# A change to a kernel

A Trainium2 kernel in raw Bass. Each change is traced through the code before it is run; then its result is given, and at the end why.

## The inputs

From the reference program:

~~~python
D_MODEL = 2048
BATCH = 1
SEQ = 256
DEPTH = 1
RET_HEADS = 8
RET_QK_DIM = 128
RET_V_DIM = 256
RET_QK_WIDTH = RET_HEADS * RET_QK_DIM
RET_V_WIDTH = RET_HEADS * RET_V_DIM
RET_CHUNK = 128
ROPE_BASE = 10000.0
S5_GROUP = 16
S5_WIDTH = D_MODEL // 2
S5_GROUPS = S5_WIDTH // S5_GROUP
S5_STATE = 64
DT_MIN = 1e-3
DT_MAX = 1e-1
D_FF = -(-8 * D_MODEL // (3 * 256)) * 256
NORM_EPS = 1e-6
GN_EPS = 1e-5
IN_SIZES = (RET_QK_WIDTH, RET_QK_WIDTH, RET_V_WIDTH, RET_V_WIDTH, S5_WIDTH, D_MODEL, D_MODEL)
IN_WIDTH = sum(IN_SIZES)
IN_SPLITS = tuple(int(s) for s in np.cumsum(IN_SIZES)[:-1])
BRANCH_WIDTH = D_MODEL // 2
N_BRANCH = 3
ATTN_HEAD_DIM = 128
ATTN_HEADS = BRANCH_WIDTH // ATTN_HEAD_DIM
ATTN_WIDTH = ATTN_HEADS * ATTN_HEAD_DIM
MOBA_BLOCK = 256
MOBA_TOPK = 3
QUERY_CHUNK = 64
GLA_HEADS = 4
GLA_VAL_DIM = BRANCH_WIDTH // GLA_HEADS
GLA_KEY_DIM = GLA_VAL_DIM // 2
GLA_KEY_WIDTH = GLA_HEADS * GLA_KEY_DIM
GLA_VAL_WIDTH = GLA_HEADS * GLA_VAL_DIM
CONV_K = 3
def setup_inputs(seed=0):
    out = dict(first_inputs(seed))
    for name, value in second_inputs(seed + 1).items():
        if name != "x":
            out[name + "_2"] = value
    return out
def setup_inputs(seed=0):
    import zlib
    import numpy as np
    out = dict(_drawn_inputs(seed))
    spreads = {}
    factors = {'ssm_a_re': 64.0,
     'norm1_w_2': 3.236,
     'gla_b_2': 8.0,
     'gla_norm_w_2': 40.344,
     'norm2_w_2': 16.528,
     'final_norm_w_2': 8.537}
    for name, (base, spread) in spreads.items():
        noise = np.random.default_rng([zlib.crc32(name.encode()), seed]).standard_normal(out[name].shape)
        drawn = base * np.exp(spread * noise) if base else spread * noise
        out[name] = __import__('jax').numpy.asarray(drawn.astype(out[name].dtype))
    for name, factor in factors.items():
        out[name] = (out[name] * factor).astype(out[name].dtype)
    return out
~~~

## The kernel

This version passes the check below. Parts that the changes do not touch are left out, as marked.

~~~python
from contextlib import ExitStack
import concourse.bass as bass
from concourse import mybir
F32 = mybir.dt.float32
F32R = mybir.dt.float32r
I32 = mybir.dt.int32
ALU = mybir.AluOpType
ACT = mybir.ActivationFunctionType
AX_X = mybir.AxisListType.X
P = 128
T = 256
D = 2048
KT = D // P
HALF = 1024 // P
FF = 5632 // P
HEADS = 8
GLA_HEADS = 4
V_DIM = 256
RANK = 16
# ... lines 20 to 36 left out
    def __init__(self, iters, blocks, outs, summed=False, beside=1):
        self.iters, self.blocks, self.outs, self.summed, self.beside = iters, blocks, outs, summed, beside
        self.opens = False
        self.tiles = [n for kind, n in blocks if kind == W]
        self.asides = len(blocks) - len(self.tiles)
# ... lines 42 to 60 left out
    ph = {
        "ada": Phase(8, [w] * 4, 0, summed=True),
        "u": Phase(2, [w] * 4 + [a] * 2, 4, beside=2),
        "heads": Phase(4, [w, w, w, a, w, w, a, w, w, w, a, w, w, a, w, w, a], 12),
        "ret": Phase(4, [w] * 8, 8),
        "glu": Phase(4, [w, w, a] * 4, 12, beside=2),
# ... lines 67 to 80 left out
        ph[name].opens = True
# ... lines 82 to 93 left out
class Own:
    def __init__(self, eng, sem):
        self.eng, self.sem, self.base, self.per, self.g, self.k, self.shift = eng, sem, 0, 0, 0, 0, 0
    def enter(self, per, g, first=0):
        self.per, self.k = per, 0
        self.g, self.shift = (0, 0) if isinstance(g, int) else (g, first * per)
    def leave(self, times=1):
        assert self.k == self.per, f"{self.k} own steps, {self.per} were stated"
        self.base += self.per * times
        self.per = self.g = self.k = self.shift = 0
# ... lines 104 to 107 left out
    def step(self, ins):
        self.eng.wait_ge(self.sem, self.mark(ins))
        if not self.per:
            self.leave_straight()
    def leave_straight(self):
        self.base, self.k = self.base + self.k, 0
def program(nc, dram, out):
    ph = schedule()
    with ExitStack() as ctx:
        def sb(stack, name, shape, dt=F32):
            return stack.enter_context(nc.sbuf_tensor(name, shape, dt))
# ... lines 119 to 144 left out
        with ExitStack() as block1:
            c_act = sb(block1, "c_act", [P, D])
            with ExitStack() as mixer:
                rope = sb(mixer, "rope_sb", [P, 2, T])
                lag = sb(mixer, "lag_sb", [P, T])
                log_g = sb(mixer, "log_g_sb", [P, HEADS])
                with ExitStack() as shared:
                    sb(shared, "ret_first", [P, HEADS - 2, 2, 2 * T])
                    aside_r = sb(shared, "aside_r", [P, D])
                with ExitStack() as shared:
                    ret = sb(shared, "ret_split", [P, HEADS, 2, 2 * T], F32R)
                merged = sb(mixer, "merged_split", [P, KT, 2 * T], F32R)
                with ExitStack() as shared:
                    sb(shared, "y_ssm_first", [P, HALF // 2, 2 * T])
                    aside_y = sb(shared, "aside_y", [P, D])
                y_ssm = sb(mixer, "y_ssm_split", [P, HALF, 2 * T], F32R)
                with ExitStack() as shared:
                    aside_u = sb(shared, "aside_u", [P, D])
# ... lines 163 to 166 left out
                with ExitStack() as shared:
                    aside_s = sb(shared, "aside_s", [P, D])
# ... lines 169 to 172 left out
                s5_x = [sb(mixer, f"s5_x{i}", [P, 2, T]) for i in range(2)]
                s5_y = sb(mixer, "s5_y", [P, T])
# ... lines 175 to 183 stand in the diff
                    scores = sb(retention, "scores", [P, 384])
                    o_t = sb(retention, "o_t", [P, 2, T])
                    std = sb(retention, "std", [P, T])
                with ExitStack() as after:
                    m_ret = sb(after, "m_ret", [P, KT, T])
                    gate = sb(after, "gate", [P, T])
                    val_a = sb(after, "val_a", [P, T])
                    val_b = sb(after, "val_b", [P, T])
                with ExitStack() as before:
                    c_tanh_half = sb(before, "c_tanh_half", [P, D])
                    s5_t = sb(before, "s5_t", [P, 12, S5_TILES])
                with ExitStack() as after:
                    y1 = sb(after, "y1", [P, KT, T])
            with ExitStack() as ffn:
                with ExitStack() as shared:
                    sb(shared, "ffn1_first", [P, FF - 8, 2 * T])
                    aside_f = [sb(shared, f"aside_f{k}", [P, D]) for k in range(2)]
# ... lines 201 to 204 left out
        with ExitStack() as block2:
            with ExitStack() as mixer:
                o_att = sb(mixer, "o_att_split", [P, HEADS, 2 * T], F32R)
                o_gla = sb(mixer, "o_gla_split", [P, GLA_HEADS, 2, 2 * T], F32R)
                with ExitStack() as early:
                    ago = sb(early, "ago_sb", [P, 2, T])
                    slopes = sb(early, "slopes_sb", [P, HEADS])
                    causal = sb(early, "causal_sb", [P, 2, P], I32)
                    carry = sb(early, "carry_sb", [P, T])
                    gla_up = sb(early, "gla_up_sb", [RANK, 512])
                    gla_b = sb(early, "gla_b_sb", [P, GLA_HEADS])
                    gla_norm = sb(early, "gla_norm_sb", [P, 2])
                    gla_ad = sb(early, "gla_ad", [RANK, T])
                    ex = sb(early, "ex", [P, 2, T])
                    pre = sb(early, "pre", [P, 2, T])
# ... lines 220 to 225 stand in the diff
                    log_a = sb(early, "log_a", [P, GLA_HEADS, T])
                    a_in = sb(early, "a_in", [P, GLA_HEADS, T])
                    a_out = sb(early, "a_out", [P, GLA_HEADS, T])
                    a_end = sb(early, "a_end", [P, GLA_HEADS, T])
# ... lines 230 to 243 stand in the diff
                    gr_t = sb(early, "gr_t", [P, 2, T])
                    gr_act = sb(early, "gr_act", [P, 2, T])
# ... lines 246 to 251 left out
                    state = [sb(early, f"state{i}", [P, T]) for i in range(3)]
                    go = sb(early, "go", [P, 2, T])
# ... lines 254 to 259 stand in the diff
                        cb = sb(conv, "conv_b", [P, T])
                        cc = sb(conv, "conv_c", [P, T])
                        cu = sb(conv, "conv_u", [P, T])
                        cp = sb(conv, "conv_p", [P, T + 2])
                        cy = sb(conv, "conv_y", [P, T])
# ... lines 265 to 267 left out
            with ExitStack() as ffn:
# ... lines 269 to 302 left out
        gr_tanh, gs_tanh, gb_tanh, mm_done, mm_hi, mm_split = (
            sem(n) for n in ("gr_tanh", "gs_tanh", "gb_tanh", "mm_done", "mm_hi", "mm_split"))
        m_done = sem("m_done")
# ... lines 306 to 317 left out
        def opening(g):
            return isinstance(g, int) and g == 0
        def bodies(eng, p, first=0, last=0):
            for g in range(first):
                yield g
            if p.iters - last == first + 1:
                yield first
            elif p.iters - last > first:
                with eng.Fori(first, p.iters - last) as g:
                    yield g
            for g in range(p.iters - last, p.iters):
                yield g
# ... lines 330 to 332 left out
        S5_TAIL = [m - len(ph["ret"].tiles) for m in S5_Y if m >= len(ph["ret"].tiles)]
# ... lines 334 to 341 left out
        ret_flat = ret[:].rearrange("p h j c -> p (h j) c")
# ... lines 343 to 374 left out
        def _(pe):
            mm = nc.tensor.matmul
            def product(p, g, o, pieces):
                count = p.out_count(g, o)
                dst = acc[o % 2]
                if not isinstance(count, int) or count > 2:
                    pe.wait_ge(evac_done, count - 2)
                for i, (m, t0, n, moving, k0) in enumerate(pieces):
                    whole, s = p.tiles_of(m), m % SLOTS
                    if t0 == 0:
                        pe.wait_ge(lo_done, p.weight_count(g, m))
                    for t in range(n):
                        end = i == len(pieces) - 1 and t == n - 1
                        mm(dst[:], hi[s][:, t0 + t, :], moving[:, k0 + t, :], start=i == 0 and t == 0, stop=False,
                           skip_group_check=True)
                        ins = mm(dst[:, T:], lo[s][:, t0 + t, :], moving[:, k0 + t, 0:T], start=False, stop=end,
                                 skip_group_check=True)
                    if t0 + n == whole:
                        ins.then_inc(slot_free[s], 1)
                    elif i == len(pieces) - 1:
                        ins.then_inc(part_done, 1)
# ... lines 396 to 416 left out
            def s5_steps(name, g, m, tail=False):
# ... lines 418 to 446 left out
            def ret_scores(g, i, n):
                pe.wait_ge(evac_done, ph["heads"].out_count(g, 6 * i - 3))
                for s in range(2):
                    for j in range(2):
                        ins = nc.tensor.transpose(p_turn[:, s * T + j * P:s * T + (j + 1) * P],
                                                  v_t[:, j, s * P:(s + 1) * P], ident[:])
                ins.then_inc(R["turned"], 1)
                pe.wait_ge(R["rope"], n)
                mm(p_score[:, 0:T], qk_rot[:, 1, 0:P], qk_rot[:, 0, :], start=True, stop=True)
                mm(p_score[:, T:T + P], qk_rot[:, 1, P:T], qk_rot[:, 0, P:T], start=True, stop=True).then_inc(R["scored"], 1)
# ... lines 457 to 472 left out
            steps = [ret_scores, ret_values, ret_mean, ret_var]
            p = ph["heads"]
            pe.wait_ge(s5_trig, 1)
            for g in bodies(pe, p, first=1):
                for m in range(12):
                    i, r = divmod(m, 6)
                    product(p, g, m, [(m, 0, 16, h, 0)])
# ... lines 480 to 500 stand in the diff
            def full_width(p, pieces, stage):
                for g in bodies(pe, p):
                    for o in range(4):
                        product(p, g, o, pieces(o))
# ... lines 505 to 512 left out
            def hidden(p, ready=None):
                if ready is not None:
                    opening_pair(p, ready)
                for g in bodies(pe, p, first=ready is not None):
                    for m in range(2 if ready is not None and opening(g) else 0, 8):
                        product(p, g, m, [(m, 0, 16, h, 0)])
# ... lines 519 to 523 left out
            def att_scores(g, i, n, par):
                pe.wait_ge(evac_done, ph["att"].out_count(g, 3 * i - 1))
                for s in range(2):
                    ins = nc.tensor.transpose(p_turn[:, s * P:(s + 1) * P], att_v[par][:, s * P:(s + 1) * P], ident[:])
                ins.then_inc(A["turned"], 1)
                for s in range(2):
                    ins = mm(p_score[:, s * T:(s + 1) * T], att_q[par][:, s * P:(s + 1) * P], att_k[par][:],
# ... lines 531 to 542 left out
            def gate_down():
                pe.wait_ge(B0["lo"], 1)
                for k in range(KT):
                    mm(p_score[0:RANK, :], wa_hi[:, k, :], h[:, k, :], start=k == 0, stop=False, skip_group_check=True)
                    ins = mm(p_score[0:RANK, T:], wa_lo[:, k, :], h[:, k, 0:T], start=False, stop=k == KT - 1,
                             skip_group_check=True)
                ins.then_inc(B0["down"], 1)
            def gate_up():
                pe.wait_ge(B0["ad"], 1)
                for n in range(GLA_HEADS):
# ... lines 553 to 555 left out
            steps = [att_scores, att_turn, att_values]
            p = ph["att"]
            opening_pair(p, 2 * KT)
            for g in bodies(pe, p, first=1):
                for m in range(12):
                    i, r = divmod(m, 3)
                    if not (opening(g) and m < 2):
                        product(p, g, m, [(m, 0, 16, h, 0)])
                    if not (opening(g) and i == 0):
                        steps[r](g, i, 4 * g + i, (i + 1) % 2)
                    elif r == 0:
# ... lines 567 to 574 stand in the diff
                    for j in range(2):
                        nc.tensor.transpose(p_turn[:, s * T + j * P:s * T + (j + 1) * P],
                                            gv_t[:, j, s * P:(s + 1) * P], ident[:])
# ... lines 578 to 605 left out
            steps = {0: gla_scores, 1: gla_states, 3: gla_values, 4: gla_var}
            p = ph["gla"]
            for g in bodies(pe, p, first=1):
# ... lines 609 to 623 stand in the diff
            pe.wait_ge(cv_split, HALF)
            for g in bodies(pe, p):
                for i in range(2):
                    for c in range(2):
                        product(p, g, 5 * i + c, [(4 * i + c, 0, 16, h, 0)])
                    product(p, g, 5 * i + 2, [(4 * i + 2, 0, 8, o_att, 0)])
                    product(p, g, 5 * i + 3, [(4 * i + 2, 8, 8, gla_flat, 0)])
                    product(p, g, 5 * i + 4, [(4 * i + 3, 0, 8, y_conv, 0)])
# ... lines 632 to 637 left out
        def _(act):
# ... lines 639 to 645 left out
            def half_out(p, g, o, m, part=None):
# ... lines 647 to 652 left out
                if not isinstance(count, int) or count > 2:
# ... lines 654 to 660 left out
            def ada_aside(name, g, i, tile):
# ... lines 662 to 666 left out
                run(mod[:, one(tile)], ada_sum[:, 5:6], ACT.Identity, bias=b_ada[:, one(tile)], scale=0.5).then_inc(mod_done, 1)
# ... lines 668 to 672 left out
            def std_of(stage):
# ... lines 674 to 677 left out
                run(rstd[:], p_norm[:, 0:T], ACT.Sqrt, bias=eps[:, 0:1], scale=1.0 / D).then_inc(std_done, 1)
# ... lines 679 to 693 left out
            def start():
# ... lines 695 to 699 left out
                run(c_tanh_half[:], c_act[:], ACT.Tanh, scale=0.5).then_inc(c_tanh, 1)
# ... lines 701 to 717 left out
            def s5_steps(name, g, m, early, tail=False, end=False):
# ... lines 719 to 733 left out
                if not tail and m in S5_Z:
# ... lines 735 to 742 left out
                    run(s5_x[i % 2][:, 1, :], p_z[:, 0:T], COPY, scale=now[:, 34:35]).then_inc(x_half, 1)
                if (S5_TILES // HALF - 1) in [i for i, _ in s5_due(name, g, m)]:
# ... lines 745 to 749 left out
                    run(s5_g[:], s5_g[:], ACT.Tanh, scale=GELU_IN).then_inc(s5_tanh, 1)
                    act.wait_ge(s5_m, n)
                    run(y_ssm[:, ut, 0:T], s5_y[:], COPY, scale=0.5).then_inc(s5_hi, 1)
            def ret_step(r, g, i, n):
                if r == 0:
                    evacuated(ph["heads"], g, 6 * i - 1)
                    run(g_act[:], g_t[:], ACT.Tanh, scale=0.5).then_inc(R["tanh"], 1)
                    act.wait_ge(R["turned"], n)
                    run(v_n[:].rearrange("p s v -> p (s v)"), p_turn[:], COPY).then_inc(R["v_n"], 1)
                elif r == 1:
                    act.wait_ge(R["summed"], n)
                    run(o_t[:].rearrange("p j t -> p (j t)"), p_o[:], COPY).then_inc(R["o"], 1)
                elif r == 2:
                    act.wait_ge(R["dev"], n)
                    run(qk_sin[:], o_t[:], ACT.Square).then_inc(R["sq"], 1)
                elif r == 4:
                    act.wait_ge(R["var"], n)
                    run(std[:], p_norm[:, T:], ACT.Sqrt, bias=eps[:, 1:2], scale=1.0 / V_DIM).then_inc(R["std"], 1)
                elif r == 5:
                    act.wait_ge(R["out"], n)
                    run(ret[:, 2 * g + i - 1, :, 0:T], o_t[:], COPY, scale=0.5).then_inc(R["hi"], 1)
# ... lines 771 to 777 left out
            p = ph["heads"]
            for g in bodies(act, p, first=1):
                own.enter(4, g, first=1)
                for m in range(12):
                    i, r = divmod(m, 6)
                    ahead(p, g, m)
                    s5_steps("heads", g, m, early=True)
                    half_out(p, g, m, m)
                    if not (opening(g) and i == 0):
                        ret_step(r, g, i, 2 * g + i)
                    if r == 3:
                        n = 2 * g + i
                        if not (opening(g) and i == 0):
                            act.wait_ge(R["masked"], n)
                        run(scores[:, 0:T], lag[:], ACT.Exp, scale=log_g[:, one(n)])
# ... lines 793 to 810 stand in the diff
                s5_steps("ret", p.iters, m - 1, early=True, tail=True)
                s5_steps("ret", p.iters, m, early=False, tail=True)
            p = ph["glu"]
            for g in bodies(act, p):
                for i in range(4):
# ... lines 816 to 820 left out
                    run(gate[:], gate[:], ACT.Tanh, scale=0.5).then_inc(gs_tanh, 1)
# ... lines 822 to 825 left out
                    run(val_b[:], val_b[:], ACT.Tanh, scale=0.5).then_inc(gb_tanh, 1)
# ... lines 827 to 829 left out
                    run(merged[:, 4 * g + i, 0:T], val_a[:], COPY, scale=0.5).then_inc(mm_hi, 1)
            def down(p, stage, y, blocks, updates=None):
                for g in bodies(act, p, last=updates == 3):
                    end = updates == 3 and isinstance(g, int)
                    for m in range(4 * blocks):
                        ahead(p, g, m, end)
# ... lines 836 to 842 stand in the diff
                            else:
                                act.wait_ge(y_done, 4 * g + (16 * updates + o + 1))
                            square_of(stage, y[:, 4 * g + o, :], 4 * g + o, o % 2)
            def ffn(p, pair0, dst, first, a, t):
                for g in bodies(act, p, first=p.opens):
                    for i in range(4):
# ... lines 849 to 851 left out
                        if p.asides and i % 2:
                            ada_aside("ffa", g, i, 4 * g + (5 * KT + i))
                        evacuated(p, g, 2 * i)
                        run(t[i % 2][:], a[i % 2][:], ACT.Tanh, scale=0.5).then_inc(f_tanh, 1)
                        half_out(p, g, 2 * i + 1, 2 * i + 1)
                        act.wait_ge(f_done, 4 * g + (pair0 + i + 1))
                        run(dst[:, 4 * g + (first + i), 0:T], a[i % 2][:], COPY, scale=0.5).then_inc(f_hi, 1)
# ... lines 859 to 868 left out
            for dst, name in ((wa_raw, "gla_down"), (ago, "ago"), (slopes, "slopes"), (causal, "chunk_causal"),
# ... lines 870 to 879 left out
            run(wa_hi[:], wa_raw[:], COPY).then_inc(B0["hi"], 1)
            def gate_half():
                act.wait_ge(B0["down"], 1)
                run(gla_ad[:], p_score[0:RANK, T:], COPY).then_inc(B0["half"], 1)
            def gate_decays():
# ... lines 885 to 894 left out
                run(a_out[:], log_a[:], ACT.Exp, scale=-1.0 / GLA_TAU)
                for n in range(GLA_HEADS):
                    for c in range(GLA_CHUNKS):
                        at = slice(64 * c, 64 * c + 64)
                        ins = run(a_end[:, n, at], log_a[:, n, at], ACT.Exp, bias=a_last[:, n, c:c + 1], scale=-1.0 / GLA_TAU)
                ins.then_inc(B0["decays"], 1)
            def att_step(r, g, i, n):
                if r == 0:
                    act.wait_ge(A["turned"], n)
                    run(av_n[:].rearrange("p s v -> p (s v)"), p_turn[:, 0:T], COPY).then_inc(A["v_n"], 1)
                    act.wait_ge(A["max"], n)
                    for s in range(2):
                        ins = run(ex[:, s, :], pre[:, s, :], ACT.Exp, bias=sm[:, 1, s:s + 1], scale=QK_SCALE,
                                  accum_out=sm[:, 2, s:s + 1])
                    ins.then_inc(A["exp"], 1)
                elif r == 1:
                    act.wait_ge(A["p_turned"], n)
                    run(ex_t[:], p_z[:, 0:T + P], COPY).then_inc(A["p_t"], 1)
                else:
                    act.wait_ge(A["summed"], n)
                    run(o_att[:, 4 * g + i - 1, 0:T], p_o[:, 0:T], COPY).then_inc(A["hi"], 1)
            p = ph["att"]
            for g in bodies(act, p, first=1):
                for m in range(12):
# ... lines 919 to 921 left out
                    if not (opening(g) and i == 0):
                        att_step(r, g, i, 4 * g + i)
                    elif r == 0:
# ... lines 925 to 932 stand in the diff
                    run(gr_act[:], gr_t[:], ACT.Tanh, scale=0.5).then_inc(B["tanh"], 1)
                    act.wait_ge(B["turned"], n)
# ... lines 935 to 938 left out
                elif r == 1:
                    act.wait_ge(B["kv"], n)
                    run(state[0][:], p_y[:, 0:T], COPY).then_inc(B["s1"], 1)
                elif r == 3:
# ... lines 943 to 945 left out
                elif r == 4:
                    act.wait_ge(B["var"], n)
                    run(go_std[:], p_norm[:, 0:T], ACT.Sqrt, bias=eps[:, 0:1], scale=1.0 / V_DIM).then_inc(B["std"], 1)
                elif r == 5:
                    act.wait_ge(B["out"], n)
                    for j in range(2):
                        ins = run(o_gla[:, 2 * g + i - 1, j, 0:T], go[:, j, :], COPY, scale=gla_norm[:, j:j + 1])
                    ins.then_inc(B["hi"], 1)
            p = ph["gla"]
            for g in bodies(act, p, first=1):
                for m in range(12):
                    i, r = divmod(m, 6)
                    ahead(p, g, m)
# ... lines 959 to 971 stand in the diff
            p = ph["mrg0"]
            for g in bodies(act, p):
                for m in range(4):
# ... lines 975 to 977 left out
                    run(t0[:, 4 * g + m, :], mg[m % 2][:], ACT.Tanh, scale=0.5).then_inc(t0_done, 1)
            p = ph["mix"]
            for g in bodies(act, p):
                for i in range(2):
# ... lines 982 to 985 left out
                    run(mg[0][:], mg[0][:], ACT.Tanh, scale=0.5)
# ... lines 987 to 989 left out
                    run(mg[1][:], mg[1][:], ACT.Tanh, scale=0.5).then_inc(mt_done, 1)
# ... lines 991 to 995 left out
                    run(mixed[:, 2 * g + i, 0:T], br[0][:], COPY, scale=0.5).then_inc(mx_hi, 1)
# ... lines 997 to 1005 left out
        def _(dve):
# ... lines 1007 to 1017 left out
            def evac(p, g, o, dst, own_use=False):
                count = p.out_count(g, o)
                dve.wait_ge(half_done, count)
                tt(dst, acc[o % 2][:, 0:T], half[o % 2][:], ADD).then_inc(evac_done, 1)
                if own_use:
                    dve.wait_ge(evac_done, count)
# ... lines 1024 to 1033 left out
            def gated(i, n, t0):
                own.step(tt(gain[:, i, :], mod[:, t0:t0 + KT], gains[:, n, :], MUL))
# ... lines 1036 to 1156 left out
            def s5_steps(name, g, m, tail=False):
# ... lines 1158 to 1180 left out
            def ret_before(r, g, i, n):
                if r == 2:
                    dve.wait_ge(R["mean"], n)
                    stt(o_t[:], pair(p_norm[:, 0:T]), -1.0 / V_DIM, o_t[:], MUL, ADD).then_inc(R["dev"], 1)
                elif r == 5:
                    dve.wait_ge(R["std"], n)
                    own.step(v.reciprocal(std[:], std[:]))
                    own.step(tt(o_t[:], o_t[:], pair(std[:]), MUL))
                    tt(o_t[:], o_t[:], g_act[:], MUL).then_inc(R["out"], 1)
            def ret_after(r, g, i, n):
                if r == 0:
                    dve.wait_ge(R["scored"], n)
                    dve.wait_ge(R["decay"], n)
                    stt(scores[:], p_score[:, 0:384], QK_SCALE, scores[:], MUL, MUL).then_inc(R["masked"], 1)
                    dve.wait_ge(R["tanh"], n)
                    stt(g_act[:], g_act[:], 1.0, g_t[:], ADD, MUL)
                elif r == 5:
                    dve.wait_ge(R["hi"], n)
                    done = ret[:, 2 * g + i - 1, :, :]
                    stt(done[:, :, T:], o_t[:], 0.5, done[:, :, 0:T], MUL, SUB).then_inc(R["done"], 1)
# ... lines 1201 to 1207 left out
            p = ph["heads"]
            for g in bodies(dve, p, first=1):
                prev = [not opening(g), True]
                own.enter(2 + len(ADA_AT) + 4 * 3 + 1 + 2 * sum(prev), g, first=1)
                for m in range(12):
                    i, r = divmod(m, 6)
                    n = 2 * g + i
                    s5_last("heads", g, m)
                    if m in ADA_AT:
                        a = ADA_AT.index(m)
                        ada_aside("heads", g, a, 5 * g + (2 * KT + 4 + a))
                    ahead(p, g, m)
                    if prev[i]:
                        ret_before(r, g, i, n)
                    dst = (qk[:, 0, :], qk[:, 1, :], v_t[:, 0, :], v_t[:, 1, :], g_t[:, 0, :], g_t[:, 1, :])[r]
                    if r == 2 and prev[i]:
                        dve.wait_ge(R["turned"], n)
                    evac(p, g, m, dst, own_use=r == 1)
                    if r == 1:
                        rotate()
                    if prev[i]:
# ... lines 1229 to 1257 stand in the diff
                for i in range(4):
                    d = 4 * g + i
                    if i == 0:
                        ahead(p, g, 0)
                    evac(p, g, 3 * i, gate[:])
                    ahead(p, g, 2 * i + 1)
                    evac(p, g, 3 * i + 1, val_a[:])
                    evac(p, g, 3 * i + 2, val_b[:], own_use=True)
                    dve.wait_ge(gb_tanh, d + 1)
                    own.step(stt(val_b[:], val_b[:], 1.0, val_a[:], ADD, MUL))
                    own.step(stt(gate[:], gate[:], 1.0, val_b[:], ADD, MUL))
                    stt(val_a[:], gate[:], 0.5, m_ret[:, d, :], MUL, ADD).then_inc(mm_done, 1)
# ... lines 1270 to 1272 left out
                    stt(merged[:, d, T:], val_a[:], 0.5, merged[:, d, 0:T], MUL, SUB).then_inc(mm_split, 1)
                own.leave(p.iters)
            p = ph["out1"]
            for g in bodies(dve, p):
                own.enter(1, g)
                for o in range(4):
                    ahead(p, g, o)
                    evac(p, g, o, y1[:, 4 * g + o, :])
                    if o == 0:
                        ada_aside("out1", g, 0, 2 * g + (4 * KT + 8))
                own.leave(p.iters)
# ... lines 1284 to 1323 left out
            tt(wa_lo[:], wa_raw[:], wa_hi[:], SUB).then_inc(B0["lo"], 1)
            v.tensor_scalar(gla_norm[:], gla_norm[:], 0.5, None, MUL).then_inc(B0["norm"], 1)
            def gate_sum():
                dve.wait_ge(B0["half"], 1)
                tt(gla_ad[:], p_score[0:RANK, 0:T], gla_ad[:], ADD).then_inc(B0["ad"], 1)
# ... lines 1329 to 1338 left out
            def att_before(r, g, i, n):
                if r == 1:
                    dve.wait_ge(A["exp"], n)
                    own.step(v.reciprocal(sm[:, 3, :], sm[:, 2, :]))
                    for s in range(2):
                        ins = v.tensor_scalar(ex[:, s, :], ex[:, s, :], sm[:, 3, s:s + 1], None, MUL)
                    ins.then_inc(A["p"], 1)
            def att_after(r, g, i, n):
                if r == 0:
                    dve.wait_ge(A["scored"], n)
                    slope = slopes[:, one(4 * g + i - 1)]
                    own.step(stt(pre[:].rearrange("p s t -> p (s t)"), ago[:].rearrange("p s t -> p (s t)"), slope, p_score[:],
                                 MUL, ADD))
                    own.step(v.tensor_reduce(sm[:, 0, :], pre[:], AX_X, ALU.max))
                    v.tensor_scalar(sm[:, 1, :], sm[:, 0, :], -QK_SCALE, None, MUL).then_inc(A["max"], 1)
                elif r == 2:
                    dve.wait_ge(A["hi"], n)
                    done = o_att[:, 4 * g + i - 1, :]
                    tt(done[:, T:], p_o[:, 0:T], done[:, 0:T], SUB).then_inc(A["done"], 1)
            p = ph["att"]
            for g in bodies(dve, p, first=1):
                peeled = opening(g)
                own.enter(3 * (3 if peeled else 4) + 2 * peeled, g, first=1)
                for m in range(12):
                    i, r = divmod(m, 3)
                    prev = not (peeled and i == 0)
                    if prev:
                        att_before(r, g, i, 4 * g + i)
                    ahead(p, g, m)
                    evac(p, g, m, (att_q, att_k, att_v)[r][i % 2][:])
                    if prev:
                        att_after(r, g, i, 4 * g + i)
                    elif r == 0:
                        gate_sum()
# ... lines 1373 to 1381 stand in the diff
            def gla_before(r, g, i, n):
                if r == 5:
                    dve.wait_ge(B["std"], n)
                    own.step(v.reciprocal(go_rstd[:], go_std[:]))
                    own.step(tt(go[:], go[:], pair(go_rstd[:]), MUL))
                    tt(go[:], go[:], gr_act[:], MUL).then_inc(B["out"], 1)
            def gla_after(r, g, i, n):
                head = 2 * g + i - 1
                if r == 0:
                    dve.wait_ge(B["tanh"], n)
                    stt(gr_act[:], gr_act[:], 1.0, gr_t[:], ADD, MUL)
                    dve.wait_ge(B["scored"], n)
                    v.copy_predicated(intra[:].rearrange("p s t -> p (s t)"), causal[:].rearrange("p s t -> p (s t)"),
                                      p_score[:, 0:T]).then_inc(B["intra"], 1)
                elif r == 1:
                    dve.wait_ge(B["s1"], n)
                    own.step(stt(state[1][:], state[0][:], a_in[:, head, 127:128], p_y[:, T:], MUL, ADD))
                    stt(state[2][:], state[1][:], a_in[:, head, 191:192], p_z[:, T:], MUL, ADD).then_inc(B["states"], 1)
                elif r == 5:
                    dve.wait_ge(B["hi"], n)
                    for j in range(2):
                        done = o_gla[:, head, j, :]
                        ins = stt(done[:, T:], go[:, j, :], gla_norm[:, j:j + 1], done[:, 0:T], MUL, SUB)
                    ins.then_inc(B["done"], 1)
# ... lines 1406 to 1416 stand in the diff
                            dve.wait_ge(B["turned"], n)
                    dst = (gq[:], gk[:], gv_t[:, 0, :], gv_t[:, 1, :], gr_t[:, 0, :], gr_t[:, 1, :])[r]
                    evac(p, g, m, dst, own_use=r == 1)
                    if r == 1:
                        stt(q_in[i][:], gq[:], QK_SCALE, a_in[:, n, :], MUL, MUL)
                        tt(k_in[:], gk[:], a_out[:, n, :], MUL)
# ... lines 1423 to 1440 stand in the diff
                        own.step(v.tensor_scalar(cy[:], cp[:, 2:], conv_w[:, ct, 2:3], None, MUL))
                        own.step(stt(cy[:], cp[:, 1:T + 1], conv_w[:, ct, 1:2], cy[:], MUL, ADD))
                        own.step(stt(cy[:], cp[:, 0:T], conv_w[:, ct, 0:1], cy[:], MUL, ADD))
# ... lines 1444 to 1450 stand in the diff
                    ahead(p, g, m)
                    if not (opening(g) and m < 2):
                        dve.wait_ge(t0_done, 4 * g + (m - 1))
                    evac(p, g, m, mg[m % 2][:])
            p = ph["mix"]
            dve.wait_ge(t0_done, KT)
            for g in bodies(dve, p):
                own.enter(2 * 2, g)
                for i in range(2):
                    d = 2 * g + i
                    for r in range(5):
                        if r in (0, 1, 2, 4):
                            ahead(p, g, 4 * i + min(r, 3))
                        evac(p, g, 5 * i + r, (mg + br)[r][:], own_use=r == 4)
# ... lines 1465 to 1473 left out
                own.leave(p.iters)
            def into_residual(name, y, updates, blocks, last=0):
                p = ph[name]
                for g in bodies(dve, p, last=last):
                    for m in range(4 * blocks):
                        ahead(p, g, m, last and isinstance(g, int))
# ... lines 1480 to 1495 left out
        def _(pool):
# ... lines 1497 to 1520 left out
            with pool.Fori(0, S5_TILES // 2) as g:
                own.enter(2 * (3 * len(levels) - 1), g)
# ... lines 1523 to 1542 left out
                own.leave(S5_TILES // 2)
            for g in bodies(pool, ph["glu"]):
                for i in range(4):
                    ada_aside("glu", g, i)
# ... lines 1547 to 1553 stand in the diff
                for i in (1, 3):
                    ada_aside("ffa", g, i)
            for stage in (3, 5, 6):
                sum_squares(stage)
def weight_tiles(w, col):
    return w[:, col:col + P].reshape(-1, P, P).transpose(1, 0, 2)
def columns(v):
    return v.reshape(-1, P).T
def layouts(i):
    import numpy as np
    ph = schedule()
    a = {k: np.asarray(v) for k, v in i.items()}
    out = {}
    def put(name, blocks):
        p = ph[name]
        flat = np.empty((p.iters, p.words), np.float32)
        it = iter(blocks)
        for g in range(p.iters):
            for off, (kind, n) in zip(p.offsets, p.blocks):
                flat[g, off:off + n * P * P] = next(ada if kind == ADA or p.summed else it).reshape(-1)
        assert next(it, None) is None
        out["w_" + name] = flat
    ada = iter(a["w_ada"][0].T.reshape(96, P, D))
    w_in, w2 = a["w_in"][0], a["w_in_2"][0]
    Q, K, V, G, U, GR, GS = 0, 1024, 2048, 4096, 6144, 7168, 9216
    put("ada", iter(()))
# ... lines 1580 to 1586 stand in the diff
    put("out1", (weight_tiles(a["w_out"][0], P * d) for d in range(KT)))
    ff = a["w_ffn_in"][0]
    pair1 = lambda f: (weight_tiles(ff, P * f), weight_tiles(ff, FF * P + P * f))
    put("ffa", (t for f in range(KT) for t in pair1(f)))
    put("ffb", (t for f in range(KT, FF) for t in pair1(f)))
    def down(w):
        for d in range(KT):
            t = weight_tiles(w, P * d)
# ... lines 1595 to 1597 left out
    put("down1", down(a["w_ffn_out"][0]))
    A3, QG, KG, VG, RG, AD, BG, CG, UC, MG = 0, 3072, 3584, 4096, 5120, 6144, 6160, 7184, 8208, 9232
    put("att", (weight_tiles(w2, A3 + 1024 * r + P * h) for h in range(HEADS) for r in range(3)))
    put("gla", (weight_tiles(w2, c) for h in range(GLA_HEADS)
                for c in (QG + P * h, KG + P * h, VG + 2 * P * h, VG + 2 * P * h + P, RG + 2 * P * h, RG + 2 * P * h + P)))
    put("conv", (weight_tiles(w2, c + P * t) for t in range(HALF) for c in (CG, UC, BG)))
    put("mrg0", (weight_tiles(w2, MG + P * d) for d in range(KT)))
    def mix():
        ba, bg, bc = a["w_br_attn_2"][0], a["w_br_gla_2"][0], a["w_br_conv_2"][0]
        for d in range(KT):
            yield weight_tiles(w2, MG + D + P * d)
            yield weight_tiles(w2, MG + 2 * D + P * d)
            yield np.concatenate([weight_tiles(ba, P * d), weight_tiles(bg, P * d)], 1)
            yield weight_tiles(bc, P * d)
    put("mix", mix())
    put("out2", (weight_tiles(a["w_out_2"][0], P * d) for d in range(KT)))
    put("ff2", (t for f in range(FF) for t in (weight_tiles(a["w_ffn_gate_2"][0], P * f), weight_tiles(a["w_ffn_up_2"][0], P * f))))
    put("down2", down(a["w_ffn_down_2"][0]))
# ... lines 1616 to 1668 left out
~~~

## The check

Each version is built for the chip and then run in the instruction-level simulator with its race detector on. The run must end, and the outputs must be finite and agree with the reference within bounds. A version can fail by a data race, a semaphore race, a deadlock, NaN or inf, wrong values, a read of memory that it has not written, or a refusal by the build. The simulator fills memory that was never written with NaN and refuses most reads of bytes that still belong to an earlier tile.

## Change 1, to the kernel above

~~~diff
--- before.py
+++ after.py
@@ -175,9 +175,9 @@
                 s5_g = sb(mixer, "s5_g", [P, T])
                 with ExitStack() as retention:
                     qk = sb(retention, "qk", [P, 2, T])
+                    v_t = sb(retention, "v_t", [P, 2, T])
                     qk_sin = sb(retention, "qk_sin", [P, 2, T])
                     qk_rot = sb(retention, "qk_rot", [P, 2, T])
-                    v_t = sb(retention, "v_t", [P, 2, T])
                     v_n = sb(retention, "v_n", [P, 2, T])
                     g_t = sb(retention, "g_t", [P, 2, T])
                     g_act = sb(retention, "g_act", [P, 2, T])
@@ -220,6 +220,11 @@
                     ex_t = sb(early, "ex_t", [P, 384])
                     av_n = sb(early, "av_n", [P, 2, P])
                     sm = sb(early, "sm", [P, 4, 2])
+                    with ExitStack() as first:
+                        with ExitStack() as shared:
+                            wa_raw = sb(shared, "wa_raw", [P, KT, RANK])
+                        wa_lo = sb(first, "wa_lo", [P, KT, RANK], F32R)
+                        wa_hi = sb(first, "wa_hi", [P, KT, RANK], F32R)
                     a_last = sb(early, "a_last", [P, GLA_HEADS, GLA_CHUNKS])
                 y_conv = sb(mixer, "y_conv_split", [P, HALF, 2 * T], F32R)
                 with ExitStack() as early:
@@ -230,14 +235,6 @@
                 t0 = sb(mixer, "merge0", [P, KT, T])
                 conv_w = sb(mixer, "conv_w_sb", [P, HALF, 3])
                 with ExitStack() as early:
-                    att_q = [sb(early, f"att_q{i}", [P, T]) for i in range(2)]
-                    att_k = [sb(early, f"att_k{i}", [P, T]) for i in range(2)]
-                    att_v = [sb(early, f"att_v{i}", [P, T]) for i in range(2)]
-                    with ExitStack() as first:
-                        with ExitStack() as shared:
-                            wa_raw = sb(shared, "wa_raw", [P, KT, RANK])
-                        wa_lo = sb(first, "wa_lo", [P, KT, RANK], F32R)
-                        wa_hi = sb(first, "wa_hi", [P, KT, RANK], F32R)
                     gq = sb(early, "gq", [P, T])
                     gk = sb(early, "gk", [P, T])
                     gv_t = sb(early, "gv_t", [P, 2, T])
@@ -254,6 +251,9 @@
                     go_sq = sb(early, "go_sq", [P, 2, T])
                     go_std = sb(early, "go_std", [P, T])
                     go_rstd = sb(early, "go_rstd", [P, T])
+                    att_q = [sb(early, f"att_q{i}", [P, T]) for i in range(2)]
+                    att_k = [sb(early, f"att_k{i}", [P, T]) for i in range(2)]
+                    att_v = [sb(early, f"att_v{i}", [P, T]) for i in range(2)]
                 with ExitStack() as late:
                     mixed = sb(late, "mixed_split", [P, KT, 2 * T], F32R)
                     with ExitStack() as conv:
@@ -480,21 +480,23 @@
                     if r < 4 and not (opening(g) and m < 6):
                         steps[r](g, i, 2 * g + i)
                     s5_steps("heads", g, m)
-            for step in steps:
-                step(p.iters, 0, HEADS)
+            ret_scores(p.iters, 0, HEADS)
             p = ph["ret"]
             for g in bodies(pe, p, first=1):
                 for m in range(8):
-                    if m % 2:
+                    if m == 4:
                         pe.wait_ge(R["done"], HEADS)
-                    product(p, g, m, [(m, 0, 16, ret_flat if m % 2 else h, 0)])
+                    product(p, g, m, [(m, 0, 16, ret_flat if m >= 4 else h, 0)])
+                    if opening(g) and m < 3:
+                        steps[m + 1](ph["heads"].iters, 0, HEADS)
                     s5_steps("ret", g, m)
-            for m in S5_TAIL:
-                s5_steps("ret", p.iters, m, tail=True)
             p = ph["glu"]
-            for g in bodies(pe, p):
+            for g in bodies(pe, p, first=1):
                 for i in range(4):
                     product(p, g, 3 * i, [(2 * i, 0, 16, h, 0)])
+                    if opening(g) and i == 0:
+                        for m in S5_TAIL:
+                            s5_steps("ret", ph["ret"].iters, m, tail=True)
                     pe.wait_ge(s5_done, HALF)
                     for c in range(2):
                         product(p, g, 3 * i + 1 + c, [(2 * i + 1, 8 * c, 8, y_ssm, 0)])
@@ -567,8 +569,7 @@
                         gate_down()
                     elif r == 1:
                         gate_up()
-            for step in steps:
-                step(p.iters, 0, HEADS, 1)
+            att_rest = steps
             def gla_scores(g, i, n, par):
                 pe.wait_ge(evac_done, ph["gla"].out_count(g, 6 * i - 3))
                 for s in range(2):
@@ -609,15 +610,21 @@
                 for m in range(12):
                     i, r = divmod(m, 6)
                     product(p, g, m, [(m, 0, 16, h, 0)])
-                    if r in steps and not (opening(g) and i == 0):
+                    if opening(g) and i == 0:
+                        if r < 3:
+                            att_rest[r](ph["att"].iters, 0, HEADS, 1)
+                    elif r in steps:
                         steps[r](g, i, 2 * g + i, (i + 1) % 2)
-            for step in steps.values():
-                step(p.iters, 0, GLA_HEADS, 1)
-            for name in ("conv", "mrg0"):
-                p = ph[name]
-                for g in bodies(pe, p):
-                    for m in range(p.outs):
-                        product(p, g, m, [(m, 0, 16, h, 0)])
+            p = ph["conv"]
+            for g in bodies(pe, p, first=1):
+                for m in range(12):
+                    product(p, g, m, [(m, 0, 16, h, 0)])
+                    if opening(g) and m in steps:
+                        steps[m](ph["gla"].iters, 0, GLA_HEADS, 1)
+            p = ph["mrg0"]
+            for g in bodies(pe, p):
+                for m in range(4):
+                    product(p, g, m, [(m, 0, 16, h, 0)])
             p = ph["mix"]
             pe.wait_ge(A["done"], HEADS)
             pe.wait_ge(B["done"], GLA_HEADS)
@@ -793,18 +800,22 @@
                         run(scores[:, T:], lag[:, 0:P], ACT.Exp, scale=log_g[:, one(n)]).then_inc(R["decay"], 1)
                     s5_steps("heads", g, m, early=False)
                 own.leave(1 if isinstance(g, int) else p.iters - 1)
-            for r in range(6):
-                ret_step(r, p.iters, 0, HEADS)
+            ret_step(0, p.iters, 0, HEADS)
             p = ph["ret"]
             for g in bodies(act, p, first=1, last=1):
                 own.enter(4, g, first=1)
                 for m in range(8):
                     ahead(p, g, m)
                     s5_steps("ret", g, m, early=True, end=isinstance(g, int) and g > 0)
-                    if m % 2:
+                    if 1 <= m <= 4:
                         evacuated(p, g, m - 1)
-                        run(gate[:], gate[:], ACT.Tanh, scale=0.5).then_inc(gr_tanh, 1)
+                        gate_r = m_ret[:, 4 * g + m - 1, :]
+                        run(gate_r, gate_r, ACT.Tanh, scale=0.5).then_inc(gr_tanh, 1)
+                    if opening(g) and m == 3:
+                        ret_step(5, ph["heads"].iters, 0, HEADS)
                     half_out(p, g, m, m)
+                    if opening(g) and m < 3:
+                        ret_step((1, 2, 4)[m], ph["heads"].iters, 0, HEADS)
                     s5_steps("ret", g, m, early=False)
                 own.leave(1 if isinstance(g, int) else p.iters - 2)
             for m in S5_TAIL:
@@ -836,7 +847,7 @@
                         if m % blocks == blocks - 1:
                             o = m // blocks
                             half_out(p, g, o, m)
-                            if p.asides and o == 3:
+                            if p.asides and o == 2:
                                 ada_aside("out1", g, 1, 2 * g + (4 * KT + 9))
                             if updates is None:
                                 evacuated(p, g, o)
@@ -925,8 +936,6 @@
                         gate_half()
                     elif r == 1:
                         gate_decays()
-            for r in range(3):
-                att_step(r, p.iters, 0, HEADS)
             def gla_step(r, g, i, n):
                 if r == 0:
                     evacuated(ph["gla"], g, 6 * i - 1)
@@ -959,13 +968,15 @@
                     half_out(p, g, m, m)
                     if not (opening(g) and i == 0):
                         gla_step(r, g, i, 2 * g + i)
-            for r in range(6):
-                gla_step(r, p.iters, 0, GLA_HEADS)
+                    elif r < 3:
+                        att_step(r, ph["att"].iters, 0, HEADS)
             p = ph["conv"]
-            for g in bodies(act, p):
+            for g in bodies(act, p, first=1):
                 for m in range(12):
                     ahead(p, g, m)
                     half_out(p, g, m, m)
+                    if opening(g) and m < 6:
+                        gla_step(m, ph["gla"].iters, 0, GLA_HEADS)
                     if m % 3 == 2:
                         act.wait_ge(cv_done, 4 * g + (m // 3 + 1))
                         run(y_conv[:, 4 * g + m // 3, 0:T], cy[:], COPY).then_inc(cv_hi, 1)
@@ -1229,29 +1240,33 @@
                         ret_after(r, g, i, n)
                     s5_steps("heads", g, m)
                 own.leave(1 if isinstance(g, int) else p.iters - 1)
-            for r in range(6):
-                ret_before(r, p.iters, 0, HEADS)
-                ret_after(r, p.iters, 0, HEADS)
-            gated(1, 1, 2 * KT)
+            ret_after(0, p.iters, 0, HEADS)
+            last_head = (ph["heads"].iters, 0, HEADS)
             p = ph["ret"]
             for g in bodies(dve, p, first=1):
-                own.enter(4 * 2 + (3 if opening(g) else 4 + 1), g, first=1)
+                own.enter(4 * 2 + (3 + 2 if opening(g) else 4 + 1), g, first=1)
                 for m in range(8):
-                    d = 4 * g + m // 2
                     s5_last("ret", g, m)
                     ahead(p, g, m)
-                    if m % 2:
+                    if opening(g) and m == 1:
+                        ret_before(2, *last_head)
+                    if opening(g) and m == 3:
+                        ret_before(5, *last_head)
+                        ret_after(5, *last_head)
+                    if m < 4:
+                        evac(p, g, m, m_ret[:, 4 * g + m, :])
+                    else:
+                        d = 4 * g + (m - 4)
                         evac(p, g, m, val_a[:], own_use=True)
                         dve.wait_ge(gr_tanh, d + 1)
-                        stt(m_ret[:, d, :], gate[:], 1.0, val_a[:], ADD, MUL).then_inc(m_done, 1)
+                        stt(m_ret[:, d, :], m_ret[:, d, :], 1.0, val_a[:], ADD, MUL).then_inc(m_done, 1)
                         dve.wait_ge(m_done, d + 1)
-                    else:
-                        evac(p, g, m, gate[:])
                     s5_steps("ret", g, m)
                 own.leave(1 if isinstance(g, int) else p.iters - 1)
             for m in S5_TAIL:
                 s5_last("ret", p.iters, m - 1)
                 s5_steps("ret", p.iters, m, tail=True)
+            gated(1, 1, 2 * KT)
             p = ph["glu"]
             for g in bodies(dve, p):
                 own.enter(4 * 2, g)
@@ -1373,9 +1388,6 @@
                     elif r == 1:
                         gate_log()
                 own.leave(1 if peeled else p.iters - 1)
-            for r in range(3):
-                att_before(r, p.iters, 0, HEADS)
-                att_after(r, p.iters, 0, HEADS)
             dve.wait_ge(B0["decays"], 1)
             v.memset(k_dec_n[:], 0.0)
             v.memset(intra[:], 0.0).then_inc(B0["zero"], 1)
@@ -1406,11 +1418,13 @@
             p = ph["gla"]
             for g in bodies(dve, p, first=1):
                 prev = [not opening(g), True]
-                own.enter(3 * sum(prev), g, first=1)
+                own.enter(3 * sum(prev) + 3 * opening(g), g, first=1)
                 for m in range(12):
                     i, r = divmod(m, 6)
                     n = 2 * g + i
                     ahead(p, g, m)
+                    if not prev[i] and r < 3:
+                        att_before(r, ph["att"].iters, 0, HEADS)
                     if prev[i]:
                         gla_before(r, g, i, n)
                         if r == 2:
@@ -1423,18 +1437,21 @@
                         tt(k_dec[:], gk[:], a_end[:, n, :], MUL).then_inc(B["qk"], 1)
                     if prev[i]:
                         gla_after(r, g, i, n)
+                    elif r < 3:
+                        att_after(r, ph["att"].iters, 0, HEADS)
                 own.leave(1 if isinstance(g, int) else p.iters - 1)
-            for r in range(6):
-                gla_before(r, p.iters, 0, GLA_HEADS)
-                gla_after(r, p.iters, 0, GLA_HEADS)
             own.step(v.memset(cp[:, 0:2], 0.0))
             p = ph["conv"]
-            for g in bodies(dve, p):
-                own.enter(4 * 4, g)
+            for g in bodies(dve, p, first=1):
+                own.enter(4 * 4 + 3 * opening(g), g, first=1)
                 for m in range(12):
                     ct, r = 4 * g + m // 3, m % 3
                     ahead(p, g, m)
+                    if opening(g) and m < 6:
+                        gla_before(m, ph["gla"].iters, 0, GLA_HEADS)
                     evac(p, g, m, (cc, cu, cb)[r][:], own_use=r > 0)
+                    if opening(g) and m < 6:
+                        gla_after(m, ph["gla"].iters, 0, GLA_HEADS)
                     if r == 1:
                         own.step(tt(cp[:, 2:], cc[:], cu[:], MUL))
                     elif r == 2:
@@ -1444,7 +1461,7 @@
                         tt(cy[:], cy[:], cb[:], MUL).then_inc(cv_done, 1)
                         dve.wait_ge(cv_hi, ct + 1)
                         tt(y_conv[:, ct, T:], cy[:], y_conv[:, ct, 0:T], SUB).then_inc(cv_split, 1)
-                own.leave(p.iters)
+                own.leave(1 if isinstance(g, int) else p.iters - 1)
             p = ph["mrg0"]
             for g in bodies(dve, p, first=1):
                 for m in range(4):
@@ -1547,7 +1564,7 @@
             clear_sum(1)
             for g in bodies(pool, ph["out1"]):
                 for o in range(4):
-                    if o == 3:
+                    if o == 2:
                         ada_aside("out1", g, 1)
                     add_square(4 * g + (KT + o + 1), o % 2)
             for g in bodies(pool, ph["ffa"]):
@@ -1580,7 +1597,8 @@
     put("u", (weight_tiles(w_in, U + P * t) for t in range(HALF)))
     put("heads", (weight_tiles(w_in, c) for h in range(HEADS)
                   for c in (Q + P * h, K + P * h, V + 2 * P * h, V + 2 * P * h + P, G + 2 * P * h, G + 2 * P * h + P)))
-    put("ret", (t for d in range(KT) for t in (weight_tiles(w_in, GR + P * d), weight_tiles(a["w_ret_out"][0], P * d))))
+    put("ret", (weight_tiles(w, c + P * d) for g in range(4) for w, c in ((w_in, GR), (a["w_ret_out"][0], 0))
+                for d in range(4 * g, 4 * g + 4)))
     glu = a["w_s5_glu"][0]
     put("glu", (t for d in range(KT) for t in (weight_tiles(w_in, GS + P * d),
                                                np.concatenate([weight_tiles(glu, P * d), weight_tiles(glu, D + P * d)], 1))))
~~~

### Trace

1. Hunks in order.
 - `v_t` moves directly behind `qk`.
 - The `wa_*` tiles move in front of `a_last`; `att_q/k/v` move behind `go_rstd`.
 - PE: the last retention head's steps after `ret_scores` go into `ret` g=0. The `ret` tile order becomes four gates, then four outputs. The S5 tail goes behind glu's first product. The attention tail goes into `gla` g=0 and the GLA tail into `conv` g=0.
 - ACT and DVE take matching moves, with new `own.enter` counts. `gate` is replaced by `m_ret` in place, and `gated(1,...)` moves later.
 - The `out1` aside moves from o==3 to o==2 on ACT and Pool.
 - `put("ret")` is reordered.

2. Retention layout, in KiB per partition from the region's start: qk 0-2, v_t 2-4, qk_sin 4-6, qk_rot 6-8, v_n 8-10, g_t 10-12, g_act 12-14, scores 14-15.5, o_t 15.5-17.5, std 17.5-18.5. Overlaid on it: m_ret 0-16, gate 16-17, val_a 17-18, val_b 18-19. At g=0, m=0..3 DVE writes `m_ret[:, 0..3]`, bytes 0-4 KiB, which are qk and v_t. Can PE still be transposing v_t? DVE ran `ret_after(0, ...)` first, which waits `R["scored"]` at 8. That increment follows the transposes on PE, and matmuls complete in program order. The score matmul waited `R["rope"]`, so qk was already consumed. This closes, and it explains the move of v_t: in its old place qk_sin lay under tiles 2 and 3 while ACT's Square still wrote it.

3. Does `val_a` at m=4 hit o_t or std? DVE at m=3 runs `ret_before(5)` (waits std) and `ret_after(5)` (waits `R["hi"]`, ACT's last read of o_t). The reads at m=3 are DVE's own; the last of them increments `R["done"]`, PE waits for that before product 4, and the m=4 evacuation waits for half 4, which follows product 4. Tiles 4-7 over qk_sin and qk_rot come at g=1. The std wait implies var, so PE is past both. This closes.

4. Can the retention tail deadlock? PE: product 0, values, product 1, mean, product 2, var, product 3, wait done. ACT: half 0, o; tanh tile 0, half 1, square; tanh tile 1, half 2, std; tanh tile 2, hi, half 3. DVE: evac 0; at m=1 `ahead`, dev, evac 1; evac 2; at m=3 out, wait hi, split, evac 3. `R["mean"]` needs product 1, whose `evac_done` demand is count-2, already met. `R["out"]` needs std from ACT m=2, and hi stands before half 3 while DVE waits for hi before evac 3. Every wait points backwards. Could ACT's early S5 step at m=3 need DVE's later S5 step? It stood before half 3 in the old order too, and DVE's S5 step stands after evac 3, which needs half 3, so it cannot. This closes.

5. Gate values: ACT at m=1..4 waits for evac m-1 and applies tanh to tile 4g+m-1 in place. DVE at m=4..7 waits `gr_tanh` d+1, which is 1..4 for g=0 and 13..16 for g=3. ACT's fourth increment at m=4 comes before half 4. `(m_ret + 1) * val_a` is the old formula with m_ret holding the tanh. The weights per g are GR tiles 4g..4g+3, then w_ret_out 4g..4g+3, and PE uses h for m<4 and ret_flat otherwise. The order agrees.

6. Own counts. ret opening: 8+3+2; `ret_before(5)` has two own steps and `ret_before(2)` none. gla opening: one previous head gives 3 (one in after 1, two in before 5), and attention gives 2+1, total 6. conv opening: 4*(1+3)+3 = 19. With conv iters=2, `bodies(first=1)` yields the integers 0 and 1, so `leave(1)` is right both times.

7. S5 tail on PE now stands behind glu product 0, while ACT and DVE still run their tail before `ahead("glu", 0, 0)`. Does product 0's `lo_done` need work queued behind the tail? The body of `ahead` is left out. Phases that open have their first two tiles handled by `opening_pair`, and a last iteration passes a true end flag to `ahead` only with `updates == 3` on ACT and `last` on DVE. That implies `ahead` prepares tiles ahead and across phase borders, so glu tile 0 is split during ret. Product 0's accumulator needs only ret's evac 6. This likely closes, with residual risk from the unseen lines.

8. Attention tail in gla. PE runs scores, turn and values after products 0, 1, 2. DVE: evac 0, max; wait exp, p, evac 1; evac 2, wait hi, done. ACT: half 0, exp; half 1, p_t; half 2, hi. There is no cycle. Do gla's writes hit att_q/k/v? They are allocated one after another in the same stack, so they are disjoint. p_o is read by DVE before evac 3, and PE's next write is at m=9 behind product 9, which waits for evac 7. Ordered. Parity 1 matches head 7.

9. wa tiles: the early stack before them is 2+1+1+2+1+2+2+1.5+1 = 13.5 KiB plus 88 bytes; two 1 KiB tiles end near 15.6, below the 16 KiB y_conv span, so they miss log_a. wa_lo aliases a_last. PE's reads of wa_lo end with `B0["down"]`, and a_last follows the half, ad and gate_up chain. wa_raw over wa_lo is the same in-place subtraction as before.

10. GLA tail in conv. y_conv tile 0 (m=2) covers ago; tile 1 (m=5) covers slopes, causal and most of carry. causal is last read in `gla_after(0)` at m=0. gla_norm lies near 6.05 KiB, in tile 3, written at m=11 after its m=5 use. cb/cc/cu/cp start behind mixed, 32 KiB into the region. The GLA tiles printed there total 17 KiB, and six hidden lines add about 9, so they end near 26, below 32. The att tiles placed last are dead by then. This closes as far as it can be formed. The steps at m=0,1,3,4 repeat gla's own wait pattern; at m=5 DVE's hi wait follows evac 5, which follows half 5, and ACT's hi stands before its cv_done wait. merge0 over a_in is written only in mrg0.

11. `out1` aside: ACT does half 2, then the aside; Pool does the aside before add_square 2 and needs only squares up to o=1. The two still match. `gated(1,...)` only runs later, before glu, outside any `enter`.

12. Forecast: no fault appears. The riskiest new access is the early evacuation into m_ret over v_t, closed by DVE's wait on `R["scored"]`. The remaining doubts are the unseen `ahead` depth at glu's first tile and the unseen GLA tile sizes. The version should pass.

Verdict before the run: it passes the check (chance of passing: 82 in 100).

### Result

The version passed the check.

## Why change 1 passed

A near version deadlocked:

~~~text
DeadlockException: Deadlock detected!
simulate(): machine quiescent with 9 timeline(s) still parked — deadlock:
  Core 0: PL waits for ACT, ACT waits for PL.
  The program has branches, so an instruction said to be still to come may never run.
  Core 0: PL is stuck at I-18644 (TensorTensor, kernel.py:1522): sq_done (Sem120) is 18 and must be >= 19. ACT I-11134 (Activation, kernel.py:679) adds 1 on each pass of its loop, and ACT is stuck in that loop at I-11169; 35 more instructions would add to it.
[cut]
~~~

From that version to this one:

~~~diff
--- before.py
+++ after.py
@@ -1565,5 +1565,5 @@
             for g in bodies(pool, ph["out1"]):
                 for o in range(4):
-                    if o == 3:
+                    if o == 2:
                         ada_aside("out1", g, 1)
                     add_square(4 * g + (KT + o + 1), o % 2)
~~~

The place most easily broken is the pairing of ACT and Pool in `out1`. ACT now runs `half_out(p, g, o, m)`, then `ada_aside("out1", g, 1, ...)` at o == 2, and only afterwards `square_of` for o == 2. Pool has a matching aside and `add_square(4 * g + (KT + o + 1), o % 2)`. At g = 0, o = 2 that call needs square 0 + 16 + 2 + 1 = 19.

This version moves Pool's aside to `if o == 2:`, ahead of `add_square`. Before it, Pool needs only squares 17 and 18, which ACT has already made, so the aside can finish and ACT goes on to square 19.

The near version differs only in leaving Pool at `if o == 3:`. Its message shows Pool stuck with `sq_done (Sem120) is 18 and must be >= 19`, while "ACT waits for PL". Pool wanted square 19 before its aside, and ACT wanted Pool's aside before square 19. That ACT was parked inside its aside is likely: the message names I-11169 without its semaphore, and the aside's body is left out.

The deciding rule comes from the code and the message: two in-order streams deadlock when each waits for work that the other issues only behind its own wait.

On a chip. No chip run of this version is shown, and a pass in the simulator leaves that open.

The trace in hindsight. Step 11 decided it: Pool's aside precedes `add_square` for o = 2 and needs squares only up to o = 1. Step 12 ranked the `m_ret` write over `v_t` as riskiest; the near run shows a break in the aside pairing instead.

Step 2 is false in "while ACT's Square still wrote it". The Square is issued after half 1 and before half 2, and evac 2 waits for half 2. The later user of `qk_sin` is likely PE's `ret_var`, after product 2; its body is left out.

Step 7 rested on the unseen `ahead`, and step 10 on "about 9" KiB of hidden tiles. The pass settles for the simulator that neither led to a failure; it does not confirm the 9 KiB.

To carry over. When a step shared by two engines moves within a loop on one of them, check that the other engine reaches its partner step before any wait on work that the first engine issues only after the shared step.
